# A change to a kernel

A Trainium2 kernel in raw Bass. Each change is traced through the code before it is run; then its result is given, and at the end why.

## The inputs

From the reference program:

~~~python
D_MODEL = 1024
BATCH = 1
SEQ = 512
DEPTH = 1
GRID_W = 64
MEM_LEN = 256
HEAD_DIM = 64
NA_HEADS = 8
NA_WIDTH = NA_HEADS * HEAD_DIM
CONV_WIDTH = D_MODEL - NA_WIDTH
MIX_WIDTH = NA_WIDTH + CONV_WIDTH
CONV_K = 3
NA_WIN_ROWS = 8
NA_WIN_COLS = 16
MEM_HEADS = 4
MEM_HEAD_DIM = 128
MEM_WIDTH = MEM_HEADS * MEM_HEAD_DIM
N_EXPERTS = 16
EC_CAPACITY_FACTOR = 2
EXPERT_FF = 2048
LN_EPS = 1e-5
DN_ALPHA = (2 * DEPTH) ** 0.25
DN_BETA = (8 * DEPTH) ** -0.25
kernel_name = "hybrid_na2d_shortconv_memxattn_ecmoe"
_drawn_inputs = setup_inputs
def setup_inputs(seed: int = 0) -> dict:
    key = jax.random.key(seed)
    ks = jax.random.split(key, 20)
    nrm = lambda k, shape, scale: jax.random.normal(k, shape, jnp.float32) * scale
    L = DEPTH
    return {
        "x": nrm(ks[0], (BATCH, SEQ, D_MODEL), 1.0),
        "mem": nrm(ks[1], (BATCH, MEM_LEN, D_MODEL), 1.0),
        "w_in": nrm(ks[2], (L, D_MODEL, 3 * NA_WIDTH + 3 * CONV_WIDTH), D_MODEL ** -0.5),
        "na_rpb": nrm(ks[3], (L, NA_HEADS, 2 * NA_WIN_ROWS - 1, 2 * NA_WIN_COLS - 1), 0.1),
        "conv_w": nrm(ks[4], (L, CONV_K, CONV_WIDTH), CONV_K ** -0.5),
        "w_mix_out": nrm(ks[5], (L, MIX_WIDTH, D_MODEL), MIX_WIDTH ** -0.5 * DN_BETA),
        "ln1_g": 1.0 + nrm(ks[6], (L, D_MODEL), 0.02),
        "ln1_b": nrm(ks[7], (L, D_MODEL), 0.02),
        "w_mem_q": nrm(ks[8], (L, D_MODEL, MEM_WIDTH), D_MODEL ** -0.5),
        "w_mem_k": nrm(ks[9], (L, D_MODEL, MEM_WIDTH), D_MODEL ** -0.5),
        "w_mem_v": nrm(ks[10], (L, D_MODEL, MEM_WIDTH), D_MODEL ** -0.5),
        "w_mem_out": nrm(ks[11], (L, MEM_WIDTH, D_MODEL), MEM_WIDTH ** -0.5 * DN_BETA),
        "ln2_g": 1.0 + nrm(ks[12], (L, D_MODEL), 0.02),
        "ln2_b": nrm(ks[13], (L, D_MODEL), 0.02),
        "w_router": nrm(ks[14], (L, D_MODEL, N_EXPERTS), D_MODEL ** -0.5),
        "w_exp_gate": nrm(ks[15], (L, N_EXPERTS, D_MODEL, EXPERT_FF), D_MODEL ** -0.5),
        "w_exp_up": nrm(ks[16], (L, N_EXPERTS, D_MODEL, EXPERT_FF), D_MODEL ** -0.5),
        "w_exp_down": nrm(ks[17], (L, N_EXPERTS, EXPERT_FF, D_MODEL), EXPERT_FF ** -0.5 * DN_BETA),
        "ln3_g": 1.0 + nrm(ks[18], (L, D_MODEL), 0.02),
        "ln3_b": nrm(ks[19], (L, D_MODEL), 0.02),
    }
def setup_inputs(seed=0):
    import zlib
    import numpy as np
    out = dict(_drawn_inputs(seed))
    spreads = {}
    factors = {'na_rpb': 8.0,
     'ln1_b': 2.804,
     'ln3_g': 24.741,
     'ln3_b': 24.153,
     'ln2_g': 2.678,
     'ln2_b': 3.719}
    for name, (base, spread) in spreads.items():
        noise = np.random.default_rng([zlib.crc32(name.encode()), seed]).standard_normal(out[name].shape)
        drawn = base * np.exp(spread * noise) if base else spread * noise
        out[name] = __import__('jax').numpy.asarray(drawn.astype(out[name].dtype))
    for name, factor in factors.items():
        out[name] = (out[name] * factor).astype(out[name].dtype)
    return out
~~~

## The kernel

This version passes the check below. Parts that the changes do not touch are left out, as marked.

~~~python
from contextlib import ExitStack
import concourse.bass as bass
import numpy as np
from concourse import mybir
F32 = mybir.dt.float32
F32R = mybir.dt.float32r
ALU = mybir.AluOpType
ACT = mybir.ActivationFunctionType
AX = mybir.AxisListType.X
P = 128
D, S, M = 1024, 512, 256
KT, TT, MT = D // P, S // P, M // P
GRID_W, ROWS = 64, S // 64
# ... lines 14 to 16 left out
E, CAP, FF = 16, 64, 2048
PAIRS = E // 2
ALPHA = float(2 ** 0.25)
EPS = 1e-5
FMIN = float(np.finfo(np.float32).min)
# ... lines 22 to 30 left out
RING_AT = 4
def place(j):
    return "xT" if j in IN_XT else FIRST_SLOT[j]
USED_FIRST = {j: max(m for m in range(j) if m not in (EARLY, SCATTERED) and place(m) == place(j))
              for j in range(FIRST_LOTS, CPP)}
def landings(j):
    return sum(2 if m in IN_HALVES else 1 for m in FIRST_SLOT if m <= j and FIRST_SLOT[m] == FIRST_SLOT[j])
# ... lines 38 to 44 stand in the diff
C_ALL = C_SEL + 4 * E
def shape_constants():
    c = np.zeros((P, C_ALL), np.float32)
    i = np.arange(P)
    row, at = i % ROWS, i % ROWS * GRID_W + i // ROWS
    c[:, C_ID:C_ID + P] = i[:, None] == i[None, :]
    c[:, C_TRI:C_TRI + P] = at[:, None] <= at[None, :]
    c[:, C_UPTO:C_UPTO + P] = row[:, None] <= row[None, :]
    c[:, C_BELOW:C_BELOW + P] = row[:, None] < row[None, :]
    c[:, C_SWAP:C_SWAP + 2 * E] = i[:, None] == (np.arange(2 * E)[None, :] + E) % (2 * E)
    c[:, C_SEL:C_SEL + 4 * E] = i[:, None] % E == np.arange(4 * E)[None, :] % E
    c[:, C_ONE:C_ONE + P] = 1
# ... lines 57 to 63 stand in the diff
PJ_X1_LOGITS, PJ_ROUTER_T, PJ_ROUTER, PJ_MO = 42, 43, 44, 45
TN_NA, TN_X1, TN_MP, TN_AFF, TN_MASK = 0, 16, 24, 32, 33
NU = 16
MU = 8
FILL = [[PJ_MK, PJ_MK + 1], [PJ_MK + 2, PJ_MK + 3], [], [PJ_MV, PJ_MV + 1]] + [[n] for n in range(PJ_C, PJ_OUT)]
CH_MK, CH_MV, CH_OUT, CH_MQ, CH_MO, CH_MO_T = 3, 4, 8, 10, 11, 12
PRE_SLOT = (0, 1, 7, 0, 1, 7, 0, 1, 7, 0, 3, 5, 4)
# ... lines 71 to 73 left out
V_PIECES, MK_PIECES, MV_PIECES, CONV_PIECES = range(8, 12), range(12, 16), range(16, 20), range(20, 32)
PIECE_PJ = list(range(8)) + [None for _ in V_PIECES] + list(range(PJ_MK, PJ_MV)) + [None for _ in MV_PIECES] \
    + list(range(PJ_C, PJ_OUT))
# ... lines 77 to 85 left out
LAST = PAIRS - 1
LAST_PARTS = {CPP - 2: 2, CPP - 1: 4}
START_FILLERS = 2
def build(nc, x, x_turned, mem_turned, dense, na_bias, conv_w, ln1_g, ln1_b,
          ln2_g, ln2_b, router, experts, ln3_g, ln3_b, consts, out):
    with ExitStack() as ctx:
        def sb(name, *shape):
            return ctx.enter_context(nc.sbuf_tensor(name, [P, *shape], F32))
        def sem(name):
            return ctx.enter_context(nc.semaphore(name))
# ... lines 96 to 99 left out
        work = sb("work", 6 * 512)
        kv = sb("kv", 2048)
        ln = sb("ln", 2, D)
        cst = sb("cst", C_N)
# ... lines 104 to 106 left out
        half_row = ctx.enter_context(nc.sbuf_tensor("half_row", [P, 1], mybir.dt.uint32))
        def parts(name, tensor, at, *shape):
            return nc.alloc_sbuf_tensor_at(name, [P, *shape], F32R, offset=nc.lookup_mloc(tensor).addr + 4 * at)
# ... lines 110 to 115 left out
        out_w = [parts(f"out_w{g}", ring, s * SLOT + SLOT // 2 * a, 2, 2, 512) for g, (s, a) in enumerate(OUT_ROOM)]
# ... lines 117 to 127 left out
        bias_room = [res[:, :, :].rearrange("p t d -> p (t d)"), ln[:, :, :].rearrange("p a d -> p (a d)")]
# ... lines 129 to 133 left out
        sc = [work[:, 512 * b:512 * b + 512].rearrange("p (j n) -> p j n", j=2) for b in range(2)]
        pr = [work[:, 1024 + 512 * b:1536 + 512 * b].rearrange("p (j n) -> p j n", j=2) for b in range(2)]
        prT = [work[:, 2048 + 512 * b:2560 + 512 * b].rearrange("p (j n) -> p j n", j=4) for b in range(2)]
        kmT = kv[:, 0:1024].rearrange("p (h m) -> p h m", h=MH)
        vm = kv[:, 1024:2048].rearrange("p (a n) -> p a n", a=MT)
        ident = cst[:, C_ID:C_ID + P]
        y_acc = xT[:, :, :].rearrange("p k t -> p (k t)").rearrange("p (t d) -> p t d", t=TT)
        xeT = yt[:, 0:1024].rearrange("p (k n) -> p k n", k=KT)
        hidT = yt[:, 1024:1536].rearrange("p (s n) -> p s n", s=4)
        ye = yt[:, 1536:2560]
        scat = yt[:, 2560:3072].rearrange("p (t n) -> p t n", t=TT)
        pick = yt[:, 3072:3584].rearrange("p (t e n) -> p t e n", t=TT, e=2)
        pick_g = yt[:, 3584:4096].rearrange("p (t e n) -> p t e n", t=TT, e=2)
        last_hidT = [hidT, work[:, 0:512].rearrange("p (s n) -> p s n", s=4)]
# ... lines 148 to 154 stand in the diff
        gate = kv[:, 64:128].rearrange("p (i t e) -> p i t e", i=PAIRS, t=TT)
        aff = kv[:, 128:192].rearrange("p (t e) -> p t e", t=TT)
        mask_tok = kv[:, 192:320].rearrange("p (a n) -> p a n", a=2)
        ranked_tok = kv[:, 320:448].rearrange("p (a n) -> p a n", a=2)
        halves = slice(0, 2 * E)
        afft, left = work[halves, 0:256], work[halves, 256:512]
        lists, least = work[halves, 512:513 + CAP], work[halves, 580:581 + CAP]
        chosen = work[halves, 1024:1536].rearrange("p (a n) -> p a n", a=2)
        threshold, above, above_of = work[halves, 700:701], work[halves, 704:705], kv[halves, 448:512]
        late = yt[:, 0:C_ALL - C_N]
        def late_const(at, width):
            return late[:, at - C_N:at - C_N + width]
        router_w = wr[:, 0:KT * EP].rearrange("p (k e) -> p k e", k=KT)
        ln2_cols = [wr[:, KT * EP + KT * n:KT * EP + KT * n + KT] for n in range(2)]
        router_t, x1_logits, o_logits = work[:, 0:512], work[:, 512:1024], work[:, 1024:1536]
        wo_router = work[:, 0:MH * EP].rearrange("p (h e) -> p h e", h=MH)
        biased = work[:, 0:KT * EP].rearrange("p (k e) -> p k e", k=KT)
        col_sums = stat[:, 64:96]
        sum_groups = [cst[:, C_SUM + n * E:C_SUM + n * E + E] for n in range(2)]
# ... lines 174 to 180 left out
        var_eps = stat[:, 26:27]
# ... lines 182 to 191 left out
        pj, ps, pt, pv = bank[0:2], bank[2:4], bank[4:6], bank[6:8]
        px = pt + pv
# ... lines 194 to 199 left out
        half_set = sem("half_set")
        ln_in = sem("ln_in")
# ... lines 202 to 232 left out
            sem(n) for n in ("silu_done", "hid_ready", "hid_turned", "hidT_kept", "ye_kept"))
        stored = sem("stored")
        mem_v_used, mem_hi_split, mem_lo_split = sem("mem_v_used"), sem("mem_hi_split"), sem("mem_lo_split")
        router_scaled, x1_part_done, o_logits_done, o_logits_kept = (
            sem(n) for n in ("router_scaled", "x1_part_done", "o_logits_done", "o_logits_kept"))
        late_in, top_round, lists_ready, swapped, above_ready = (
            sem(n) for n in ("late_in", "top_round", "lists_ready", "swapped", "above_ready"))
# ... lines 240 to 247 stand in the diff
        def pre_flat(c):
            return ring[:, PRE_SLOT[c] * SLOT:(PRE_SLOT[c] + 1) * SLOT]
        def pre_chunk(c):
            return pre_flat(c).rearrange("p (k n) -> p k n", k=4 if c == CH_MO else KT)
        def chunk_in(eng, c):
            eng.wait_ge(pre_in[PRE_SLOT[c]], 16 * PRE_SLOT[1:c + 1].count(PRE_SLOT[c]))
        def out_group(g):
# ... lines 255 to 279 left out
        low, high, both = slice(0, 512), slice(512, 1024), slice(0, 1024)
        early_in_norm = [(0, both, ln[:, 0, :]), (1, both, ln[:, 1, :])]
        early_in_choice = [(2, both, work[:, 1024:2048]), (3, low, work[:, 512:1024])]
# ... lines 283 to 285 left out
        scattered_late = [(0, both, work[:, 2048:3072]), (1, high, yt[:, 2048:2560]), (2, both, kv[:, 1024:2048]),
                          (3, low, yt[:, 2560:3072]), (3, high, kv[:, 512:1024])]
        scattered = [*scattered_in_queries, *scattered_late]
        def room_of(parts, k, c):
            for row, cols, room in parts:
                if row == k and cols.start <= 512 * c < cols.stop:
# ... lines 292 to 296 left out
        def exp_two(pair, j):
            return experts[bass.ds(CPP // 2 * pair + j // 2, 1)].rearrange("c p (k n) -> (c p) k n", k=8)
# ... lines 299 to 310 left out
        def _(sp):
            def load_pre(c):
                sp.dma_start(pre_flat(c), dense[c]).then_inc(pre_in[PRE_SLOT[c]], 16)
            def load_exp(j, rows=slice(0, 4)):
                landed = xT_in if j in IN_XT else exp_in[FIRST_SLOT[j]]
                sp.dma_start(exp_chunk(j, True)[:, rows], exp_src(0, j)[:, rows]).then_inc(landed, 16)
            def load_rooms(j, rooms, landed):
                for row, cols, room in rooms:
                    sp.dma_start(room, exp_src(0, j)[:, row, cols]).then_inc(landed, 16)
            def load_two(j, pair):
# ... lines 321 to 324 left out
                for rows, landed in ((slice(0, 6), half_in), (slice(6, 8), two_landed(j))):
                    sp.dma_start(room[:, rows], src[:, rows]).then_inc(landed, 16)
            def load_x(m):
                k = slice(2 * m, 2 * m + 2)
# ... lines 329 to 343 left out
            sp.dma_start(cst[:], consts[:, 0:C_N]).then_inc(cst_in, 16)
# ... lines 345 to 366 left out
            load_exp(IN_XT[0], slice(2, 4))
# ... lines 368 to 373 left out
            sp.dma_start(late, consts[:, C_N:C_ALL]).then_inc(late_in, 16)
# ... lines 375 to 380 left out
            load_exp(IN_XT[0], slice(0, 2))
# ... lines 382 to 386 left out
            load_rooms(EARLY, early_in_norm, early_in)
            for j in range(FIRST_LOTS, CPP):
                if j in IN_HALVES:
                    sp.wait_ge(half_used, IN_HALVES.index(j) + 1)
                    load_exp(j, slice(0, 2))
                    sp.wait_ge(exp_used, USED_FIRST[j] + 1)
                    load_exp(j, slice(2, 4))
# ... lines 394 to 399 stand in the diff
                    load_two(j, i)
            for j in range(CPP - 2):
                sp.wait_ge(exp_used, LAST * CPP + (j - SLOTS + 1))
                sp.dma_start(exp_chunk(j, False), exp_src(LAST, j)).then_inc(one_in[j % SLOTS], 16)
            for j in LAST_PARTS:
                sp.wait_ge(exp_used, LAST * CPP + (j - SLOTS + 1))
                rows = 4 // LAST_PARTS[j]
                for n, landed in enumerate(last_in[j]):
                    sp.dma_start(exp_chunk(j, False)[:, rows * n:rows * n + rows],
                                 exp_src(LAST, j)[:, rows * n:rows * n + rows]).then_inc(landed, 16)
# ... lines 410 to 415 left out
        def _(pool):
            nc.gpsimd.memset(neg_half, -0.5).then_inc(half_set, 1)
            for a in range(2):
                k = slice(4 * a, 4 * a + 4)
# ... lines 420 to 434 left out
            pool.wait_ge(half_set, 1)
            def inverse_std(n):
                pool.wait_ge(var_ready, n + 1)
                nc.gpsimd.tensor_tensor(rstd(n % TT), var_eps, neg_half, ALU.pow).then_inc(rstd_ready, 1)
            for g in POOL_GROUPS[len(POOL_EARLY):]:
                out_low(g)
            for n in range(2 * TT):
                inverse_std(n)
                for g in range(2 * n, min(2 * n + 2, MQ_GROUPS)):
                    k = slice(2 * g, 2 * g + 2)
                    pool.wait_ge(mq_hi_split, g + 1)
                    nc.gpsimd.tensor_tensor(mq_w[1][:, k, :], pre_chunk(CH_MQ)[:, k, :], mq_w[0][:, k, :].bitcast(F32),
                                            ALU.subtract).then_inc(mq_lo_split, 1)
                if n == TT - 1:
                    for h in range(MO_GROUPS):
                        pool.wait_ge(mo_hi_split, h + 1)
                        nc.gpsimd.tensor_tensor(mo_w[1][:, h, :], pre_chunk(CH_MO)[:, h, :],
                                                mo_w[0][:, h, :].bitcast(F32), ALU.subtract).then_inc(mo_lo_split, 1)
            pool.wait_ge(exp_used, IN_XT[-1] + 1)
# ... lines 454 to 459 stand in the diff
            nc.gpsimd.memset(row_rstd, 0.0).then_inc(half_set, 1)
            pool.wait_ge(half_set, 2)
# ... lines 462 to 467 stand in the diff
                                         bass.IndirectOffsetOnAxis(ap=half_row[:, 0:1], axis=0), last_rows, None)\
                .then_inc(rows_stored, 16)
        @block.scalar
        def _(act):
            def load_ln(g, b):
                act.dma_start(ln[:, 0, :], g.to_broadcast([P, D])).then_inc(ln_in, 16)
                act.dma_start(ln[:, 1, :], b.to_broadcast([P, D])).then_inc(ln_in, 16)
# ... lines 475 to 479 left out
            def split(p):
# ... lines 481 to 486 left out
                nc.scalar.activation(piece[:, p % 2, 0, :, :], raw_piece(p), ACT.Copy).then_inc(hi_split, 1)
            def keep_turn(n, dst):
                act.wait_ge(turned, n + 1)
                nc.scalar.activation(dst, pt[n % 2][:, :].rearrange("p (a b) -> p a b", a=4), ACT.Copy)\
                    .then_inc(turn_kept[n % 2], 1)
            def keep_proj(n, dst, width=512):
                act.wait_ge(projected, n + 1)
                nc.scalar.activation(dst, pj[n % 2][:, 0:width], ACT.Copy).then_inc(proj_kept[n % 2], 1)
            def split_x(k):
                act.wait_ge(x_in[k // 2], 16)
                nc.scalar.activation(x_hi[:, k, :], x_raw[:, k, :], ACT.Copy).then_inc(x_hi_kept, 1)
            def split_first(a):
                k = slice(4 * a, 4 * a + 4)
                act.wait_ge(first_in, 16)
                nc.scalar.activation(piece[:, 0, 0, k, :], raw_piece(0)[:, k, :], ACT.Copy).then_inc(first_hi, 1)
# ... lines 502 to 509 left out
            nc.scalar.activation(edge_x[0].rearrange("p k (s t) -> p k s t", s=2), edge_tokens(x_raw), ACT.Copy)                .then_inc(edge_hi_kept, 1)
            for n in range(4):
                split(n + 2)
                act.wait_ge(projected, n + 1)
                nc.scalar.activation(qT[:, n, :], pj[n % 2][:, :], ACT.Copy, scale=NAD ** -0.5)\
# ... lines 515 to 523 left out
            for a in range(2):
                k = slice(4 * a, 4 * a + 4)
                nc.scalar.activation(m_hi[:, k, :], memT[:, k, :], ACT.Copy).then_inc(mem_hi_split, 1)
# ... lines 527 to 529 left out
            for a in range(2):
                nc.scalar.activation(vp[:, a, :], px[a][:, :], ACT.Copy).then_inc(v_kept_act, 1)
            def keep_att(hp):
                act.wait_ge(pv_done, 4 * hp + 4)
                nc.scalar.activation(y_hi[:, hp, :], pv[hp % 2][:, :], ACT.Copy).then_inc(att_hi, 1)
            def split_out(g):
                raw, hi, _ = out_group(g)
                nc.scalar.activation(hi, raw, ACT.Copy).then_inc(out_hi, 1)
            for u in range(NU):
# ... lines 539 to 554 left out
                for n in FILL[u]:
# ... lines 556 to 562 left out
                    elif n >= PJ_B:
                        act.wait_ge(conv_gated, n - PJ_B + 1)
                        nc.scalar.activation(y_hi[:, 4 + n - PJ_B, :], pj[n % 2][:, :], ACT.Copy).then_inc(conv_hi, 1)
# ... lines 566 to 589 left out
            for g in range(MQ_GROUPS):
                k = slice(2 * g, 2 * g + 2)
                nc.scalar.activation(mq_w[0][:, k, :], pre_chunk(CH_MQ)[:, k, :], ACT.Copy).then_inc(mq_hi_split, 1)
            def keep_x1(t):
                for a in range(2):
                    n = TN_X1 + 2 * t + a
                    act.wait_ge(turned, n + 1)
                    nc.scalar.activation(x_hi[:, 4 * a:4 * a + 4, P * t:P * t + P],
                                         pt[n % 2][:, :].rearrange("p (a b) -> p a b", a=4), ACT.Copy).then_inc(x1_hi, 1)
# ... lines 599 to 606 left out
            def keep_mem(v):
                t, hp = divmod(v, 2)
                act.wait_ge(pv_done, NU + v + 1)
                nc.scalar.activation(o_hi[:, 2 * hp:2 * hp + 2, P * t:P * t + P],
                                     pv[v % 2][:, 0:256].rearrange("p (j n) -> p j n", j=2), ACT.Copy)\
# ... lines 612 to 620 left out
            for h in range(MH):
                keep_proj(PJ_MQ + 4 + h, cq[:, h, 256:512], 256)
                nc.scalar.activation(mo_w[0][:, h, :], pre_chunk(CH_MO)[:, h, :], ACT.Copy).then_inc(mo_hi_split, 1)
# ... lines 624 to 636 left out
            act.wait_ge(o_logits_done, 1)
            nc.scalar.activation(o_logits, ps[1][:, :], ACT.Copy).then_inc(o_logits_kept, 1)
            act.wait_ge(lmaxed, 1)
            nc.scalar.activation(aff, aff, ACT.Exp).then_inc(lexped, 1)
            def keep_silu(i, e, g):
                act.wait_ge(exp_used, i * CPP + (CPE * e + 4 * g + 3))
                nc.scalar.activation(silu[g], bank[2 * g][:, :], ACT.Silu).then_inc(silu_done, 1)
# ... lines 644 to 678 stand in the diff
                keep_hidden(LAST, 1, g, last_hidT[g])
        @block.tensor
        def _(pe):
            def turn(n, blocks):
                if n >= 2:
                    pe.wait_ge(turn_kept[n % 2], n // 2)
                for a, (src, rows, cols) in enumerate(blocks):
# ... lines 686 to 701 left out
            def keep_clock(n):
                for _ in range(n):
                    nc.tensor.matmul(pv[0][:, 0:128], ident, cst[:, 0:128], start=True, stop=True)
# ... lines 705 to 743 left out
            for _ in range(START_FILLERS):
                nc.tensor.matmul(px[0][:, :], kv[:, 0:P], kv[:, 0:512], start=True, stop=True)
# ... lines 746 to 769 left out
            def mem_v(p):
# ... lines 771 to 784 left out
                last = p == MV_PIECES[-1]
                for j in range(2):
                    for t in range(MT):
                        mm = nc.tensor.matmul(acc[t], m_hi[:, k0 + j, P * t:P * t + P], lo[:, j, :], start=False,
                                              stop=last and j == 1)
                        if last and j == 1:
                            mm.then_inc(projected, 1)
                if not last:
                    mm.then_inc(mem_v_used, 1)
            def na_scores(u):
# ... lines 795 to 800 left out
                for j in range(2):
                    h = slice(64 * j, 64 * j + 64)
# ... lines 803 to 811 left out
            def na_pv(u):
# ... lines 813 to 817 left out
                for j in range(2):
                    for a in range(2):
                        v = vp[:, (g + a) % 4, NAD * (2 * hp + j):NAD * (2 * hp + j) + NAD]
                        mm = nc.tensor.matmul(pv[hp % 2][64 * j:64 * j + 64, P * g:P * g + P], v,
# ... lines 822 to 842 left out
            def mix_out(t):
                for c in range(2):
                    n = PJ_OUT + 2 * t + c
                    pe.wait_ge(proj_kept[n % 2], n // 2)
                    for i, k in enumerate(OUT_ORDER):
# ... lines 848 to 907 left out
            def mem_pv(v):
# ... lines 909 to 912 left out
                for j in range(2):
                    for a in range(2):
                        mm = nc.tensor.matmul(pv[v % 2][:, P * j:P * j + P], vm[:, a, P * (2 * hp + j):P * (2 * hp + j) + P],
# ... lines 916 to 933 left out
            def router_products(n, sources, start, stop):
                for k in range(KT):
                    g = slice(EP * (k % 4), EP * (k % 4) + EP)
# ... lines 937 to 949 left out
            def router_turned():
# ... lines 951 to 956 left out
                nc.tensor.matmul(pj[n % 2][:, E * MH:E * MH + 2 * E], cst[:, C_ONE:C_ONE + P], col_sums, start=True,
# ... lines 958 to 978 left out
            for part, o in enumerate((o_hi, o_lo)):
# ... lines 980 to 996 left out
            for r in range(CAP // 8 - 1):
# ... lines 998 to 1001 left out
            nc.tensor.matmul(ps[0][halves, 0:1 + CAP], late_const(C_SWAP, 2 * E)[halves, :], lists, start=True, stop=True)\
# ... lines 1003 to 1010 left out
            nc.tensor.matmul(ranks, cst[:, C_TRI:C_TRI + P], mask_tok, start=True, stop=False)
# ... lines 1012 to 1014 left out
            nc.tensor.matmul(ranks[:, 1, :], cst[halves, C_ONE:C_ONE + P], above_of, start=False, stop=True).then_inc(ranked, 1)
            keep_clock(6)
            def gather(k0, k1):
                for k in range(k0, k1):
                    for t in range(TT):
                        mm = nc.tensor.matmul(pv[k // 4][:, P * (k % 4):P * (k % 4) + P], res[:, t, P * k:P * k + P],
                                              pick[:, t].rearrange("p e n -> p (e n)"), start=t == 0, stop=t == TT - 1)
                if k1 % 4 == 0:
                    mm.then_inc(gathered, 1)
            def expert_in(i, j, first, last=False):
                if last:
# ... lines 1026 to 1034 left out
                elif j == CPP - 2:
                    pe.wait_ge(half_in, i * 16)
                elif j % 2 == 0:
                    pe.wait_ge(two_landed(j), i * 48 + (16 * (j // SLOTS) - 32))
            def turn_scat():
                pe.wait_ge(picked, PAIRS + 1)
                for t in range(TT):
# ... lines 1042 to 1065 stand in the diff
                    mm = nc.tensor.matmul(pv[n][:, :], scat[h, t, :], last_y[h, :], start=True, stop=True)
                mm.then_inc(last_mixed, 1)
            def lay_rows():
                for n in range(2):
                    for t in range(TT):
                        mm = nc.tensor.matmul(bank[5][64 * n:64 * n + 64, :], pick[:, t, 1, :],
                                              y_acc[:, t, 512 * n:512 * n + 512], start=t == 0, stop=False)
                mm.then_inc(rows_laid, 1)
            def turn_hid(g):
                pe.wait_ge(hid_ready, 4 * LAST + 2 + g + 1)
                if g:
                    pe.wait_ge(hidT_kept, 4 * LAST + 2 + g)
# ... lines 1078 to 1080 left out
            def last_down():
                def down(g, c):
                    j = CPE + 8 + 2 * g + c
                    for s in range(4):
# ... lines 1085 to 1087 left out
                        elif s == 0:
                            expert_in(LAST, j, False, last=True)
# ... lines 1090 to 1094 left out
                pe.wait_ge(hidT_kept, 4 * LAST + 2 + 1)
# ... lines 1096 to 1098 left out
                pe.wait_ge(hidT_kept, 4 * LAST + 2 + 2)
# ... lines 1100 to 1104 left out
            def scatter_before(i, cs):
                for c in cs:
# ... lines 1107 to 1111 left out
                    mm = nc.tensor.matmul(pv[(c + 1) % 2][:, :], scat[:, t, :], ye[:, 512 * n:512 * n + 512],
                                          start=True, stop=True)
                    mm.then_inc(mixed, 1)
            def pair(i, first=False, last=False):
# ... lines 1116 to 1120 left out
                for e in range(2):
                    if e and not last:
# ... lines 1123 to 1125 left out
                        for t in range(TT):
                            mm = nc.tensor.transpose(pv[0][:, P * t:P * t + P], pick_g[:, t].rearrange("p e n -> p (e n)"),
                                                     ident)
                        mm.then_inc(mixed, 1)
                    for g in range(2):
                        if not first or e:
                            pe.wait_ge(hid_ready, i * 4 + (2 * e + g - 1))
                        for n in range(4):
# ... lines 1134 to 1144 left out
                            expert_in(i, j, first, last)
# ... lines 1146 to 1148 left out
                                    mm = nc.tensor.matmul(bank[2 * g + n % 2][64 * c:64 * c + 64, :],
                                                          xeT[:, kk, 64 * e:64 * e + 64],
                                                          exp_rhs(j, first, k, c), start=kk == 0, stop=kk == KT - 1)
                                if first and k == 1 and j in [USED_FIRST[m] for m in IN_HALVES]:
                                    mm.then_inc(half_used, 1)
                            mm.then_inc(exp_used, 1)
                            if last and j == 4:
# ... lines 1156 to 1167 stand in the diff
                            if last and j == CPE + 4:
                                pe.wait_ge(last_kept, 2 * TT)
                                lay_rows()
                            if last and j == CPE + 5:
                                turn_hid(0)
                    if e and not last:
                        pe.wait_ge(ye_kept, i * 4 + 2)
                    if e and last:
                        last_down()
                        return
                    for g in range(2):
# ... lines 1179 to 1189 left out
                        for c in range(2):
                            j = CPE * e + 8 + 2 * g + c
                            expert_in(i, j, first, last)
# ... lines 1193 to 1201 left out
            with pe.Fori(1, LAST) as i:
                pair(i)
            pair(LAST, last=True)
        @block.vector
        def _(dve):
# ... lines 1207 to 1215 left out
            nc.vector.memset(kv[:, 0:512], 1.0).then_inc(ones_set, 1)
# ... lines 1217 to 1223 left out
            def normalise(u):
# ... lines 1225 to 1227 left out
                for j in range(2):
                    last = nc.vector.tensor_scalar(pr[b][:, j, :], pr[b][:, j, :], rsum[b][:, j:j + 1], None, ALU.mult)
                last.then_inc(probs_ready, 1)
            def taps(m, second):
                y, u = taps_out[:, m, :], uT[:, m, :]
                def add(to, of, tap):
                    return nc.vector.scalar_tensor_tensor(y[:, to], u[:, of], cw[:, tap, m:m + 1], y[:, to], ALU.mult, ALU.add)
                if not second:
                    dve.wait_ge(proj_kept[(PJ_H + m) % 2], (PJ_H + m) // 2 + 1)
                    link(nc.vector.tensor_scalar(y, u, cw[:, 1, m:m + 1], None, ALU.mult))
                    add(slice(1, 8), slice(S - 8, S - 1), 0)
                    link(add(slice(8, S), slice(0, S - 8), 0))
                    return
                add(slice(S - 8, S - 1), slice(1, 8), 2)
                link(add(slice(0, S - 8), slice(8, S), 2))
            def att_low(hp):
                dve.wait_ge(att_hi, hp + 1)
                nc.vector.tensor_tensor(y_lo[:, hp, :], pv[hp % 2][:, :], y_hi[:, hp, :].bitcast(F32), ALU.subtract)\
                    .then_inc(att_kept[hp % 2], 1)
            for a in range(2):
                k = slice(4 * a, 4 * a + 4)
# ... lines 1249 to 1256 left out
            for u in range(NU):
# ... lines 1258 to 1261 left out
                for j in range(2):
                    last = nc.vector.tensor_tensor_reduce(sc[b][:, j, :], ps[j][:, M * b:M * b + M],
                                                          bias[KIND[u % 4]][:, 2 * (u // 4) + j, :], -1.0, -FMIN, ALU.add,
                                                          ALU.min, nmax[b][:, j:j + 1])
                last.then_inc(maxed, 1)
# ... lines 1267 to 1296 left out
            def variance(t, nth):
# ... lines 1298 to 1300 left out
                nc.vector.tensor_scalar(var_eps, mv_of(t)[:, 1:2], EPS, None, ALU.add).then_inc(var_ready, 1)
            def gain(buf, t, nth):
                dve.wait_ge(ln_in, 32 * (nth // TT + 1))
                row = buf[:, t, :]
                nc.vector.scalar_tensor_tensor(row, row, mv_of(t)[:, 0:1], ln[:, 0, :], ALU.subtract, ALU.mult)\
                    .then_inc(gained, 1)
            def shift(buf, t, nth):
                dve.wait_ge(gained, nth + 1)
                dve.wait_ge(rstd_ready, nth + 1)
                row = buf[:, t, :]
                nc.vector.scalar_tensor_tensor(row, row, rstd(t), ln[:, 1, :], ALU.mult, ALU.add).then_inc(normed, 1)
# ... lines 1312 to 1315 left out
            def by_expert(v):
                return bass.AP(v.tensor, v.offset, [list(v.ap[0]), [1, KT], [0, EP]])
            def scale_router():
                link(nc.vector.tensor_tensor(biased, router_w, by_expert(ln2_cols[1]), ALU.mult))
                link(nc.vector.tensor_tensor(router_w, router_w, by_expert(ln2_cols[0]), ALU.mult))
                for n, w in enumerate((router_w, biased)):
                    last = nc.vector.tensor_reduce(col_sums[:, E * n:E * n + E],
                                                   w.rearrange("p k e -> p e k")[:, 0:E, :], AX, ALU.add)
                last.then_inc(router_scaled, 1)
            def add_half(first, t, a):
# ... lines 1326 to 1328 left out
                nc.vector.scalar_tensor_tensor(r, r, ALPHA, pj[n % 2][:, :], ALU.mult, ALU.add)\
# ... lines 1330 to 1358 left out
            def mem_low(v):
                t, hp = divmod(v, 2)
                at = (slice(None), slice(2 * hp, 2 * hp + 2), slice(P * t, P * t + P))
                dve.wait_ge(mem_hi, v + 1)
                nc.vector.tensor_tensor(o_lo[at], pv[v % 2][:, 0:256].rearrange("p (j n) -> p j n", j=2),
# ... lines 1364 to 1400 left out
            def per_tile(a, step=1):
                return bass.AP(a.tensor, a.offset, [list(a.ap[0]), [step, TT], [0, E]])
            def per_expert(n):
                v = router_sums[:, n, :]
                return bass.AP(v.tensor, v.offset, [list(v.ap[0]), [0, TT], [1, E]])
# ... lines 1406 to 1409 left out
            link(nc.vector.tensor_tensor(aff, ps[1][:, 0:TT * E].rearrange("p (t e) -> p t e", t=TT), aff, ALU.add))
            dve.wait_ge(rstd_ready, 2 * TT)
            link(nc.vector.tensor_tensor(aff, aff, per_tile(rstd(0)), ALU.mult))
            link(nc.vector.tensor_tensor(aff, aff, per_expert(1), ALU.add))
# ... lines 1414 to 1416 left out
            link(nc.vector.tensor_reduce(lsum, aff, AX, ALU.add))
# ... lines 1418 to 1420 left out
            nc.vector.tensor_copy(gate.rearrange("p i t e -> p t i e"), aff.rearrange("p t (i e) -> p t i e", e=2))\
# ... lines 1422 to 1427 left out
            rounds = CAP // 8
# ... lines 1429 to 1438 left out
            other = ps[0][halves, 0:1 + CAP]
            other = bass.AP(other.tensor, other.offset + CAP, [list(other.ap[0]), [-1, 1 + CAP]])
# ... lines 1441 to 1444 left out
            link(nc.vector.tensor_reduce(above, chosen[:, 0, :], AX, ALU.add))
# ... lines 1446 to 1456 left out
            link(nc.vector.tensor_tensor(rank.rearrange("p i t e -> p t i e"), in_pairs[0], in_pairs[1], ALU.add))
            ranks = cst[:, C_RANK:C_RANK + CAP]
            ranks = bass.AP(ranks.tensor, ranks.offset, [list(ranks.ap[0]), [0, 2 * TT], [1, CAP]])
            one = pick.rearrange("p t e n -> p (t e) n")
            one_g = pick_g.rearrange("p t e n -> p (t e) n")
            def picks(i):
                def by_slot(a):
                    v = a[:, bass.ds(i, 1)]
                    return bass.AP(v.tensor, v.offset, [list(v.ap[0]), [1, 2 * TT], [0, CAP]])
                nc.vector.tensor_tensor(one, ranks, by_slot(rank), ALU.is_equal).then_inc(half_picked, 1)
                dve.wait_ge(half_picked, i + 1)
                nc.vector.tensor_tensor(one_g, one, by_slot(gate), ALU.mult).then_inc(picked, 1)
# ... lines 1469 to 1472 left out
            def keep_gathered(i):
                for a in range(2):
                    dve.wait_ge(gathered, i * 2 + (a + 1))
                    nc.vector.tensor_copy(xeT[:, 4 * a:4 * a + 4, :], pv[a][:, :].rearrange("p (k n) -> p k n", k=4))\
                        .then_inc(xe_kept, 1)
            def experts(i, last=False):
                def gated_twice():
                    v, w = pick[:, :, 0:1, :], gate[:, LAST, :, 0:1]
                    nc.vector.tensor_tensor(
                        pick_g, bass.AP(v.tensor, v.offset, [list(v.ap[0]), [2 * CAP, TT], [0, 2], [1, CAP]]),
                        bass.AP(w.tensor, w.offset, [list(w.ap[0]), [2, TT], [0, 2], [0, CAP]]), ALU.mult).then_inc(picked, 1)
                def keep_scat():
                    dve.wait_ge(scat_turned, 1)
# ... lines 1486 to 1496 stand in the diff
                    dve.wait_ge(last_mixed, t + 1)
                    for n in range(2):
# ... lines 1499 to 1504 stand in the diff
                    set_half_sum()
                for e in range(2):
                    if e and last:
                        dve.wait_ge(y_started, 2)
                    elif e:
                        dve.wait_ge(mixed, i * MIX + 1)
                        nc.vector.tensor_copy(scat, pv[0][:, :].rearrange("p (t n) -> p t n", t=TT)).then_inc(mix_kept, 1)
                        picks(i + 1)
                    for g in range(2):
                        if e and last and g == 0:
                            for t in range(3):
                                add_last(t)
                        dve.wait_ge(exp_used, i * CPP + (CPE * e + 4 * g + 4))
                        dve.wait_ge(silu_done, i * 4 + (2 * e + g + 1))
                        if e and last:
                            nc.vector.scalar_tensor_tensor(hid[g], bank[2 * g + 1][:, :], slot_gate, silu[g], ALU.mult, ALU.mult)\
                                .then_inc(hid_ready, 1)
                        else:
                            nc.vector.tensor_tensor(hid[g], bank[2 * g + 1][:, :], silu[g], ALU.mult).then_inc(hid_ready, 1)
# ... lines 1524 to 1530 stand in the diff
                if last:
                    return
                keep_gathered(i + 1)
                dve.wait_ge(y_started, 2)
                for c in range(2 * TT):
                    t, n = divmod(c, 2)
                    dve.wait_ge(mixed, i * MIX + (c + 2))
                    y = y_acc[:, t, 512 * n:512 * n + 512]
                    nc.vector.tensor_tensor(y, pv[(c + 1) % 2][:, :], y, ALU.add).then_inc(mix_kept, 1)
# ... lines 1540 to 1542 left out
            with dve.Fori(0, LAST) as i:
                experts(i)
            experts(LAST, last=True)
            dve.wait_ge(exp_used, LAST * CPP + CPP)
            link(nc.vector.bn_stats(bn[:, 0, :], bank[5][:, :]))
            nc.vector.bn_aggr(half_mv, bn[:, 0, :]).then_inc(half_stats, 1)
            dve.wait_ge(halves_joined, 1)
            dve.wait_ge(half_stats, 1)
            nc.vector.tensor_copy(row_mv[:, 0:1], bank[4][:, 0:1])
# ... lines 1552 to 1557 stand in the diff
            dve.wait_ge(row_rstd_ready, 1)
            nc.vector.scalar_tensor_tensor(last_rows, last_rows, row_rstd, last_b, ALU.mult, ALU.add).then_inc(rows_normed, 1)
_INS = ["x", "x_turned", "mem_turned", "dense", "na_bias", "conv_w", "ln1_g", "ln1_b", "ln2_g", "ln2_b", "router", "w_exp", "ln3_g", "ln3_b"]
def expert_chunks(gate, up, down):
    out = np.empty((E, CPE, P, 4, 1024), np.float32)
    for n in range(8):
        w = (gate, up)[n % 2][0].reshape(E, 2, 4, P, 2, 1024)
        out[:, n] = w[:, n % 4 // 2, :, :, n // 4].transpose(0, 2, 1, 3)
    out[:, 8:] = down[0].reshape(E, 4, 4, P, D).transpose(0, 1, 3, 2, 4)
    return out.reshape(E * CPE // 2, 2, P, SLOT).transpose(0, 2, 1, 3).reshape(E * CPE // 2, P, 2 * SLOT)
def by_column(x):
    return x.reshape(ROWS, GRID_W, D).transpose(1, 0, 2).reshape(S, D)
def bias_table(rpb):
    i = np.arange(P)
    x = np.arange(16)
    cols = [np.where(x < 8, x, 48 + x)] + [16 * n - 8 + x for n in (1, 2, 3)]
    out = np.empty((P, 3, NAH, 2, 16, ROWS), np.float32)
    dr = np.arange(ROWS)[None, None, :] - (i % 8)[:, None, None] + ROWS - 1
    for kind, g in enumerate((0, 1, 3)):
        col = (16 * g + i // 8)[:, None, None]
        start = np.clip(col - WIN_C // 2, 0, GRID_W - WIN_C)
        for a in range(2):
            key = cols[(g + a) % 4][None, :, None]
            dc = np.clip(key - col, 1 - WIN_C, WIN_C - 1) + WIN_C - 1
            ok = (key >= start) & (key < start + WIN_C)
            for h in range(NAH):
                out[:, kind, h, a] = np.where(ok, rpb[h][dr, dc], np.float32(FMIN))
    return out.reshape(P, 3 * NAH * 2 * 16 * ROWS)
def by_row(w):
    return w.reshape(-1, P, w.shape[1]).transpose(1, 0, 2)
def dense_chunks(w_in, w_out, w_q, w_k, w_v, w_o):
    def pieces(w):
        return by_row(w).reshape(P, KT, 4, P).transpose(0, 2, 1, 3)
# ... lines 1591 to 1594 left out
    return np.stack([c.reshape(P, SLOT) for c in chunks])
def router_columns(w, g, b):
    padded = np.zeros((P, KT, EP), np.float32)
    padded[:, :, 0:E] = by_row(w)
    return np.concatenate([padded.reshape(P, KT * EP), g.reshape(KT, P).T, b.reshape(KT, P).T], axis=1)
def kernel(**inputs):
# ... lines 1601 to 1604 left out
    laid = {
        "router": router_columns(*(np.asarray(inputs[n])[0] for n in ("w_router", "ln2_g", "ln2_b"))),
        "x": by_column(np.asarray(inputs["x"])[0]),
        "x_turned": by_row(by_column(np.asarray(inputs["x"])[0]).T),
        "na_bias": bias_table(np.asarray(inputs["na_rpb"])[0]),
        "mem_turned": by_row(np.asarray(inputs["mem"])[0].T),
        "dense": dense_chunks(*(np.asarray(inputs[w])[0] for w in ("w_in", "w_mix_out", "w_mem_q", "w_mem_k",
                                                                   "w_mem_v", "w_mem_out"))),
        "w_exp": expert_chunks(*(np.asarray(inputs[f"w_exp_{w}"]) for w in ("gate", "up", "down"))),
    }
    for name in _INS:
        a = laid[name] if name in laid else inputs[name]
        a = np.ascontiguousarray(a)
# ... lines 1618 to 1624 left out
    return r.results[0]["out_0"].reshape(1, GRID_W, ROWS, D).transpose(0, 2, 1, 3).reshape(1, S, D)
~~~

## The check

Each version is built for the chip and then run in the instruction-level simulator with its race detector on. The run must end, and the outputs must be finite and agree with the reference within bounds. A version can fail by a data race, a semaphore race, a deadlock, NaN or inf, wrong values, a read of memory that it has not written, or a refusal by the build. The simulator fills memory that was never written with NaN and refuses most reads of bytes that still belong to an earlier tile. The race detector takes semaphore waits and drains, with what follows from them, as order. Queue order serves between TensorE's matmuls and transposes, except in the row-tile case below; on another engine it does not order a compute instruction's write after an earlier compute instruction's read, whatever the distance. It also counts as data races, when nothing orders them, two engines on one PSUM bank and 32-partition quadrant, reads included; two matmuls from different row tiles of one tiling mode into one bank and quadrant; and two Pool instructions in which different Q7 cores both read or both write the same 16 partitions, the cores being counted from each operand's start partition. A wait on an engine's compute instruction covers its earlier compute instructions. Most reads of SBUF or PSUM bytes last written under another tensor's name are refused, padding included.

## Change 1, to the kernel above

~~~diff
--- before.py
+++ after.py
@@ -38,7 +38,8 @@
 C_ID, C_TRI, C_ONE, C_RANK = 0, 128, 256, 384
 C_SUM = C_RANK + CAP
 C_HALF_ROW = C_SUM + 2 * E
-C_N = C_HALF_ROW + 2 * 4
+C_HALF = C_HALF_ROW + 2 * 4
+C_N = C_HALF + 1
 C_UPTO, C_BELOW = C_N, C_N + 128
 C_SWAP = C_BELOW + 128
 C_SEL = C_SWAP + 2 * E
@@ -57,7 +58,8 @@
     c[:, C_RANK:C_RANK + CAP] = np.arange(1, CAP + 1)
     for n, of in enumerate((1, ALPHA)):
         c[:, C_SUM + n * E:C_SUM + n * E + E] = np.where(i[:, None] % EP == np.arange(E)[None, :], of, 0)
-    c[:, C_HALF_ROW:C_HALF_ROW + 2 * TT] = (2 * (P * np.arange(TT)[None, :, None] + i[:, None, None]) + np.arange(2)).reshape(P, 2 * TT)
+    c[:, C_HALF_ROW:C_HALF_ROW + 2 * TT:2] = 2 * (P * np.arange(TT)[None, :] + i[:, None])
+    c[:, C_HALF] = i // 64
     return c
 KIND = (0, 1, 1, 2)
 PJ_MK, PJ_MV, PJ_C, PJ_H, PJ_B, PJ_OUT, PJ_MQ = 8, 12, 14, 18, 22, 26, 34
@@ -148,7 +150,8 @@
         last_y = ye[:, 0:512]
         last_rows, last_g, last_b = work[:, 2048:2560], work[:, 2560:3072], kv[:, 512:1024]
         half_sum = kv[:, 1024:1152]
-        half_rows = cst[:, C_HALF_ROW:C_HALF_ROW + 2 * TT].rearrange("p (t n) -> p t n", t=TT)
+        of_token = cst[:, C_HALF_ROW:C_HALF_ROW + 2 * TT].rearrange("p (t n) -> p t n", t=TT)
+        ln3_rows = [work[0:1, 2048:3072], kv[0:1, 1024:2048]]
         silu = [work[:, 512 * b:512 * b + 512] for b in range(2)]
         hid = [work[:, 1024 + 512 * b:1536 + 512 * b] for b in range(2)]
         rank = kv[:, 0:64].rearrange("p (i t e) -> p i t e", i=PAIRS, t=TT)
@@ -240,8 +243,9 @@
         last_in = {j: [sem(f"last_in{j}_{n}") for n in range(count)] for j, count in LAST_PARTS.items()}
         scat_turned, scat_kept, last_ye, last_mixed, last_kept = (
             sem(n) for n in ("scat_turned", "scat_kept", "last_ye", "last_mixed", "last_kept"))
-        slots_found, slots_kept, ln_spread, ln_kept, rows_laid = (
-            sem(n) for n in ("slots_found", "slots_kept", "ln_spread", "ln_kept", "rows_laid"))
+        slots_found, slots_kept, ln_spread, ln_halved, rows_laid = (
+            sem(n) for n in ("slots_found", "slots_kept", "ln_spread", "ln_halved", "rows_laid"))
+        gates_set = sem("gates_set")
         half_sum_set, half_stats, halves_joined, row_var_ready, row_rstd_ready, row_gained, rows_normed, rows_stored = (
             sem(n) for n in ("half_sum_set", "half_stats", "halves_joined", "row_var_ready", "row_rstd_ready", "row_gained",
                              "rows_normed", "rows_stored"))
@@ -394,6 +398,8 @@
                     continue
                 sp.wait_ge(exp_used, USED_FIRST[j] + 1)
                 load_exp(j)
+            for row, to in zip((ln3_g, ln3_b), ln3_rows):
+                sp.dma_start(to, row).then_inc(ln_in, 16)
             with sp.Fori(1, LAST) as i:
                 for j in range(0, CPP, 2):
                     sp.wait_ge(exp_used, i * CPP + (j - SLOTS + 2))
@@ -454,6 +460,9 @@
             for a in range(2):
                 nc.gpsimd.tensor_scalar(y_acc[:, 2 * a:2 * a + 2, :], res[:, 2 * a:2 * a + 2, :], ALPHA, None,
                                         ALU.mult).then_inc(y_started, 1)
+            pool.wait_ge(ln_in, 32 * 3)
+            for a in range(2):
+                nc.gpsimd.partition_broadcast(ln[:, a, :], ln3_rows[a]).then_inc(ln_spread, 1)
             for n in range(2 * TT, 3 * TT):
                 inverse_std(n)
             pool.wait_ge(half_stats, 1)
@@ -462,6 +471,9 @@
             pool.wait_ge(row_var_ready, 1)
             nc.gpsimd.tensor_tensor(row_rstd, row_var, neg_half, ALU.pow).then_inc(row_rstd_ready, 1)
             pool.wait_ge(slots_kept, 1)
+            pool.wait_ge(row_gained, 1)
+            nc.gpsimd.memset(var_eps, 0.0).then_inc(half_set, 1)
+            pool.wait_ge(half_set, 3)
             pool.wait_ge(stored, 16 * TT)
             pool.wait_ge(rows_normed, 1)
             nc.gpsimd.indirect_dma_start(out.rearrange("o s (n c) -> (o s n) c", n=2),
@@ -644,35 +656,26 @@
             def keep_hidden(i, e, g, to):
                 act.wait_ge(hid_turned, i * 4 + (2 * e + g + 1))
                 nc.scalar.activation(to, bank[4][:, :].rearrange("p (s n) -> p s n", s=4), ACT.Copy).then_inc(hidT_kept, 1)
-            def keep_spread_ln():
-                for a, to in enumerate((last_g, last_b)):
-                    act.wait_ge(ln_spread, a + 1)
-                    for n in range(2):
-                        nc.scalar.activation(ln[:, a, 512 * n:512 * n + 512], pv[n][:, :], ACT.Copy).then_inc(ln_kept, 1)
-                    act.wait_ge(ln_kept, 4 * a + 2)
-                    for n in range(2):
-                        h = slice(64 * n, 64 * n + 64)
-                        nc.scalar.activation(to[h, :], ln[h, a, 512 * n:512 * n + 512], ACT.Copy).then_inc(ln_kept, 1)
-                    act.wait_ge(ln_kept, 4 * a + 4)
             def experts(i, last=False):
                 for e in range(1 if last else 2):
                     for g in range(2):
                         keep_silu(i, e, g)
-                    if last:
-                        keep_spread_ln()
                     for g in range(2):
                         keep_hidden(i, e, g, hidT)
                     act.wait_ge(exp_used, i * CPP + CPE * (e + 1))
                     if last:
                         nc.scalar.activation(last_y, bank[5][:, :], ACT.Copy).then_inc(last_ye, 1)
+                        act.wait_ge(ln_spread, 2)
+                        for a, to in enumerate((last_g, last_b)):
+                            for n in range(2):
+                                h = slice(64 * n, 64 * n + 64)
+                                nc.scalar.activation(to[h, :], ln[h, a, 512 * n:512 * n + 512], ACT.Copy).then_inc(ln_halved, 1)
                         continue
                     for n in range(2):
                         nc.scalar.activation(ye[64 * e:64 * e + 64, 512 * n:512 * n + 512],
                                              bank[5][64 * n:64 * n + 64, :], ACT.Copy).then_inc(ye_kept, 1)
             with act.Fori(0, LAST) as i:
                 experts(i)
-            for a, row in enumerate((ln3_g, ln3_b)):
-                act.dma_start(ln[0:1, a, :], row).then_inc(ln_in, 16)
             experts(LAST, last=True)
             for g in range(2):
                 keep_silu(LAST, 1, g)
@@ -1042,24 +1045,12 @@
                     mm = nc.tensor.transpose(pv[0][:, P * t:P * t + P], pick_g[:, t].rearrange("p e n -> p (e n)"), ident)
                 mm.then_inc(scat_turned, 1)
             def find_slots():
-                for n in range(2):
-                    for a in range(2):
-                        for t in range(TT):
-                            of = half_rows[:, t, n:n + 1] if a == 0 else gate[:, LAST, t, 1:2]
-                            mm = nc.tensor.matmul(pv[1][64 * n:64 * n + 64, a:a + 1], pick[:, t, 1, :], of,
-                                                  start=t == 0, stop=t == TT - 1)
+                pe.wait_ge(gates_set, 1)
+                for t in range(TT):
+                    v = pick[:, t, 1, :]
+                    twice = bass.AP(v.tensor, v.offset, [list(v.ap[0]), [0, 2], [1, CAP]])
+                    mm = nc.tensor.matmul(pv[1][:, 0:2], twice, of_token[:, t, :], start=t == 0, stop=t == TT - 1)
                 mm.then_inc(slots_found, 1)
-            def spread_ln(a):
-                if a == 0:
-                    pe.wait_ge(scat_kept, 1)
-                    pe.wait_ge(slots_kept, 1)
-                    pe.wait_ge(ln_in, 32 * 3)
-                else:
-                    pe.wait_ge(ln_kept, 2)
-                for n in range(2):
-                    mm = nc.tensor.matmul(pv[n][:, :], cst[0:1, C_ONE:C_ONE + P], ln[0:1, a, 512 * n:512 * n + 512],
-                                          start=True, stop=True)
-                mm.then_inc(ln_spread, 1)
             def last_scatter(t):
                 for n in range(2):
                     h = slice(64 * n, 64 * n + 64)
@@ -1156,12 +1147,11 @@
                                 pe.wait_ge(mix_kept, LAST * MIX)
                                 turn_scat()
                                 find_slots()
-                            if last and j in (6, 7):
-                                spread_ln(j - 6)
                             if last and e and g == 0:
                                 if n == 0:
                                     pe.wait_ge(last_ye, 1)
-                                    pe.wait_ge(ln_kept, 6)
+                                    pe.wait_ge(scat_kept, 1)
+                                    pe.wait_ge(slots_kept, 1)
                                 else:
                                     pe.wait_ge(last_kept, 2 * n)
                                 last_scatter(n)
@@ -1486,11 +1476,12 @@
                     nc.vector.tensor_copy(scat, pv[0][:, :].rearrange("p (t n) -> p t n", t=TT)).then_inc(scat_kept, 1)
                 def keep_slots():
                     dve.wait_ge(slots_found, 1)
-                    nc.vector.tensor_copy(half_row[:, :], pv[1][:, 0:1])
+                    nc.vector.tensor_tensor(half_row[:, :], pv[1][:, 0:1], cst[:, C_HALF:C_HALF + 1], ALU.add)
                     nc.vector.tensor_copy(slot_gate, pv[1][:, 1:2]).then_inc(slots_kept, 1)
                 def set_half_sum():
                     a, b = ident[:, 0:64], ident[:, 64:128]
                     a, b = (bass.AP(v.tensor, v.offset, [list(v.ap[0]), [0, 2], [1, 64]]) for v in (a, b))
+                    dve.wait_ge(ln_spread, 2)
                     link(nc.vector.tensor_tensor(half_sum.rearrange("p (a n) -> p a n", a=2), a, b, ALU.add))
                     nc.vector.tensor_scalar(half_sum, half_sum, 0.5, None, ALU.mult).then_inc(half_sum_set, 1)
                 def add_last(t):
@@ -1499,6 +1490,7 @@
                         y = y_acc[:, t, 512 * n:512 * n + 512]
                         nc.vector.tensor_tensor(y, pv[n][:, :], y, ALU.add).then_inc(last_kept, 1)
                 if last:
+                    nc.vector.tensor_copy(of_token[:, :, 1:2], gate[:, LAST, :, 1:2]).then_inc(gates_set, 1)
                     gated_twice()
                     keep_scat()
                     keep_slots()
@@ -1524,7 +1516,7 @@
                         if e and last and g == 0:
                             add_last(3)
                             dve.wait_ge(rows_laid, 1)
-                            dve.wait_ge(ln_kept, 8)
+                            dve.wait_ge(ln_spread, 2)
                         if e and last:
                             for t in range(2 * g, 2 * g + 2):
                                 norm_sums(t)
@@ -1552,6 +1544,7 @@
             link(nc.vector.tensor_scalar(row_mv[:, 1:2], bank[4][:, 1:2], EPS, None, ALU.add))
             link(nc.vector.tensor_tensor(row_off, half_mv[:, 0:1], row_mv[:, 0:1], ALU.subtract))
             nc.vector.scalar_tensor_tensor(row_var, row_off, row_off, row_mv[:, 1:2], ALU.mult, ALU.add).then_inc(row_var_ready, 1)
+            dve.wait_ge(ln_halved, 4)
             nc.vector.scalar_tensor_tensor(last_rows, bank[5][:, :], row_mv[:, 0:1], last_g, ALU.subtract, ALU.mult)\
                 .then_inc(row_gained, 1)
             dve.wait_ge(row_gained, 1)
~~~

### Trace

1. Hunks in order.
 - Constants: `C_HALF` at 488, `C_N` 488 to 489; `C_UPTO` onward shift by one column.
 - `shape_constants`: even columns of `C_HALF_ROW` get twice the token row; odd ones stay 0; `C_HALF` gets `i // 64`.
 - Views: `of_token` in `cst`; `ln3_rows` in row 0 of `work` 2048:3072 and `kv` 1024:2048.
 - Semaphores: `ln_kept` goes; `ln_halved`, `gates_set` come.
 - SP: two row loads into `ln3_rows`, on `ln_in`, before the pair loop.
 - Pool: two `partition_broadcast` into `ln`; later a memset of `var_eps`, `half_set` to 3.
 - ACT: `keep_spread_ln` and its row DMAs go; four copies into `last_g`, `last_b` follow `last_ye`.
 - PE: `find_slots` becomes four matmuls into `pv[1][:, 0:2]`; `spread_ln` goes; waits before `last_scatter` change.
 - DVE: an add in `keep_slots`, a wait in `set_half_sum`, the gate copy, a wait changed to `ln_spread`, a wait on `ln_halved`.

2. Constants. 384+64=448, +32=480, +8=488, so `C_N` is 489. `late = yt[:, 0:C_ALL - C_N]` has unchanged width, and the loads `consts[:, 0:C_N]` and `consts[:, C_N:C_ALL]` still partition the table. `cst` grows by 4 bytes per partition; the space total cannot be formed from the printed lines. The slice with step 2 has four columns, and the right side is (128, 4). The shapes agree.

3. Do the slot numbers keep their value? Before, column n held 2·row+n. Now `find_slots` sums 2·row over one-hot `pick`, and `keep_slots` adds `C_HALF`, which is 0 for partitions 0-63 and 1 for 64-127. `twice` has free dims [0,2],[1,64]: 128 stationary columns, so output partitions p and p+64 carry slot p mod 64. For token 511 and upper half: 1022+1=1023, the last of the 1024 half rows. The value is exact in fp32. The second output column is the gate of expert 1, as `gate[:, LAST, t, 1:2]` gave before. Values are preserved.

4. Who writes the odd columns of `of_token`? `nc.vector.tensor_copy(of_token[:, :, 1:2], gate[:, LAST, :, 1:2])`, [128,4,1] on both sides, increments `gates_set`; PE does `pe.wait_ge(gates_set, 1)`. No other printed read touches those columns. The add in `keep_slots` has one PSUM input and one SBUF input, both starting at partition 0, within VectorE's limit of one PSUM tensor input.

5. Bank `pv[1]`. `find_slots` runs at j=4 after `mix_kept, LAST * MIX`, so DVE has finished its reads of the previous mixing. `keep_scat` reads `pv[0]` while PE writes `pv[1]`: separate banks. The next printed write is `last_scatter(0)`, now behind `scat_kept` and `slots_kept`. Those are the waits that `spread_ln(0)` used to carry; ACT no longer reads the two banks, so the loss of `ln_kept, 6` frees nothing. For n=1..3 `last_kept, 2 * n` stays. Closed by `pe.wait_ge(slots_kept, 1)`.

6. Are the rooms of `ln3_rows` free when SP writes? They carried a scattered chunk of pair 0 (`scattered_late`, rows 0 and 2). SP has by then passed the wait for j=CPP-1, `USED_FIRST[j] + 1`, in either loop branch that loads. The values of `SCATTERED`, `EARLY` and the slots are left out. The scattered and early chunks are not loaded by this loop, and the last lot's predecessor in its room is a late chunk, but the printed lines do not prove the number. No conflict is visible. During the pair loop `silu` and `hid` use `work` 0:2048, and `rank` and `gate` use `kv` below 128, so nothing printed overwrites the rows.

7. Does `ln_in` race? Two earlier pairs of loads make 64, and SP adds 32. DVE's waits for 32 and 64 lie before picks and gather, all upstream of the `exp_used` value SP awaited. The new increments are thus ordered after them. `pool.wait_ge(ln_in, 32 * 3)` needs all six loads in full, as the Trainium skill's DMA page asks: only the full count means landed.

8. The broadcasts. Pool writes `ln[:, a, :]` after that wait, so after the normalisations and, under step 6's proviso, after the early chunk in `ln` was consumed. Source partition 0 and destination start partition 0 are the same in both; they write different halves, and the neighbouring `y_acc` scaling starts at partition 0 too. No core mapping differs. Operands are SBUF, so GpSimd may touch them. The Trainium skill does not say more about this instruction.

9. Readers of `ln`. DVE waits `ln_spread, 2` before the final norms; ACT waits it before its four copies. The rows' bytes are reused by `half_sum` (`kv` 1024:1152), by `last_g` (`work` 2560:3072), and by `last_rows`. `set_half_sum` waits `ln_spread, 2`; ACT's copies follow the same wait; `last_rows` follows `ln_halved, 4`. `last_b` at `kv` 512:1024 does not overlap the row. Each reuse is after Pool's read completed.

10. `last_g` and `last_b`: two tensors times two 64-partition halves make four increments, exactly `dve.wait_ge(ln_halved, 4)`, before the first read of `last_g`; `last_b` is read later still.

11. Could a wait circle? DVE at `experts(LAST)`: gate copy, `gated_twice`, then `scat_turned`, which PE gives at j=4 after `picked` and `gates_set`; both precede it on DVE. `set_half_sum` waits for Pool, whose broadcasts depend only on SP's row loads and on `y_started`'s prior wait. PE at e=1 awaits `last_ye`, which ACT issues before its `ln_spread` wait. Does the long list of waits at Pool's tail loop back? `row_gained` comes from DVE before DVE awaits `row_rstd_ready`, and Pool has already issued the increment for that. No cycle.

12. The memset of `var_eps`. Pool read it in `inverse_std(3 * TT - 1)`, and queue order alone would not protect the write. Between them stands `pool.wait_ge(half_set, 2)` on the later `row_rstd` memset, covering earlier Pool work. DVE's last write came before `var_ready`. `half_set` then goes 1, 2, 3, all Pool's own. Some aliases in `stat` are left out; the name is separate from `row_rstd` as printed, and the memset follows `row_gained`, when the row statistics have been read.

13. `half_row` is written by the add, covered by `slots_kept` on the following copy, and Pool waits on it before the indirect store. `slot_gate` is read by DVE after `set_half_sum`'s `link` steps, as earlier.

14. Weighing. No printed line shows a fault. The riskiest access is SP's write of `ln3_rows` over pair 0's chunk, closed as far as visible by `sp.wait_ge(exp_used, USED_FIRST[j] + 1)`; next is the reuse of those bytes, closed by the `ln_spread` waits. Residual doubt lies in omitted chunk numbers, and in acceptance of the zero-step stationary pattern and of the broadcast. The forecast is a pass.

Verdict before the run: it passes the check (chance of passing: 77 in 100).

### Result

The version was refused by the build.

~~~text
AssertionError: matmul: the stationary operand (lhsT) lowers to [[4096, 128], [0, 2], [1, 64]], which must be a [K, M] pattern with exactly one free dimension (got 3 dims including the partition dim); slice or rearrange lhsT so its free dims merge (the compiler back end: "RHS AP can only have one free dimension")
  line 683, in build: @block.tensor
  line 1194, in _: pair(LAST, last=True)
  line 1149, in pair: find_slots()
  line 1052, in find_slots: mm = nc.tensor.matmul(pv[1][:, 0:2], twice, of_token[:, t, :], start=t == 0, stop=t == TT - 1)
~~~

## Trying a fix

The message refuses the stationary operand of a matmul for having two free dimensions where exactly one is allowed; its last frame is the matmul in `find_slots`. `twice` keeps the partition dimension of `pick[:, t, 1, :]`, [4096, 128], and adds [0, 2] and [1, 64]. A step of 0 over 2 followed by a step of 1 over 64 cannot merge into one step over 128. The change set this off with `twice`; the old loop passed the 64 plain columns. A repair must still put each slot's row and gate on partitions p and p+64. One product per half, with `pick[:, t, 1, :]` as stationary and both columns of `of_token` moving, does so without a copy or another room. No other printed stationary operand has a zero step; the remaining ones in `add`, `picks` and `gated_twice` feed VectorE.

~~~diff
--- before.py
+++ after.py
@@ -1047,8 +1047,8 @@
             def find_slots():
                 pe.wait_ge(gates_set, 1)
-                for t in range(TT):
-                    v = pick[:, t, 1, :]
-                    twice = bass.AP(v.tensor, v.offset, [list(v.ap[0]), [0, 2], [1, CAP]])
-                    mm = nc.tensor.matmul(pv[1][:, 0:2], twice, of_token[:, t, :], start=t == 0, stop=t == TT - 1)
+                for n in range(2):
+                    for t in range(TT):
+                        mm = nc.tensor.matmul(pv[1][64 * n:64 * n + 64, 0:2], pick[:, t, 1, :], of_token[:, t, :],
+                                              start=t == 0, stop=t == TT - 1)
                 mm.then_inc(slots_found, 1)
             def last_scatter(t):
~~~

The stationary operand now has one free dimension of 64, and the moving one has 2 columns. The two accumulation groups cover different quadrants of `pv[1]`, so the second start clears nothing of the first. The last matmul carries `slots_found` and covers the earlier seven. No room or semaphore count changes. The build stopped here, so a later fault may be hidden: the broadcast, the uint32 add, or the rooms of `ln3_rows`, whose chunk numbers are left out. A pass is likelier than not. Chance of passing: 75 in 100.

The patched version passed the check.

The run confirms that the build takes the plain operand and that no hidden fault stops the check; the patched version was not run on a chip. The patch cures the fault for the check. It gives up the single product per token tile: eight matmuls stand where the change had four. `add` holds no zero-step view. Besides `picks` and `gated_twice`, such views stand in `by_expert`, `per_tile`, `per_expert`, `ranks` and `set_half_sum`, all for VectorE, and in `load_ln` as DMA sources.

## Why change 1 failed

The rule comes from the message: a matmul's lhsT is a [K, M] pattern "with exactly one free dimension". A zero-step repeat in front of a run of columns stays a second one. Before the change, `find_slots` met the rule by writing each half of the output partitions with its own matmul, with `pick[:, t, 1, :]` as the stationary operand.

On a chip. The build refuses this version, so no program exists and nothing reaches a chip.

The trace in hindsight. Step 3 read the pattern correctly, "`twice` has free dims [0,2],[1,64]: 128 stationary columns", and then checked only the values, assuming that a two-dim stationary pattern is legal. Step 14 named "acceptance of the zero-step stationary pattern" as residual doubt but tested nothing, and its sentence "No printed line shows a fault" is false: the printed view `twice` is the fault. The printed code offered a hint: stationary operands such as the old `pick[:, t, 1, :]` have one free dim, while the zero-step views of SBUF appear as VectorE operands.

Step 11 is wrong to put `scat_turned` after `gates_set`: of the two, `turn_scat` waits for `picked`, and it is `slots_found` that follows `gates_set`; its conclusion stands. Step 6 left the rooms' freedom unproved; the patched version keeps those lines and passes, so the check finds no fault there.

To carry over. When a change hands a plain (not DoubleRow) matmul a new lhsT, write out its free dims and merge them where strides allow; if more than one remains, a zero-step repeat included, the build refuses it.
